# A change to a kernel

A Trainium2 kernel in Tile for eight cores. Each change is traced through the code before it is run; then its result is given, and at the end why.

## The inputs

From the reference program:

~~~python
D_MODEL = 1024
BATCH = 1
SEQ = 1024
DEPTH = 1
CHUNK = 64
D_MIX = D_MODEL
POOL_W = D_MIX // 2
POOL_WINDOWS = (2, 4, 8, 16)
N_POOL = len(POOL_WINDOWS)
POOL_GROUP = POOL_W // N_POOL
ATT_W = D_MIX - POOL_W
N_HEADS = 8
HEAD_DIM = ATT_W // N_HEADS
LEFT_CHUNKS = 8
BAND = (LEFT_CHUNKS + 1) * CHUNK
MAX_REL = 128
N_REL = 2 * MAX_REL + 1
D_FF = 2816
CONV_K = 3
PLE_DIM = 256
IN_COLS = POOL_W + 3 * ATT_W
EPS = 1e-6
kernel_name = "hybrid_pool_chunkattn_convffn_ple"
_drawn_inputs = setup_float32
def setup_float32(seed: int = 0) -> dict:
    key = jax.random.key(0)
    ks = jax.random.split(key, 20)
    f32 = jnp.float32
    nrm = lambda k, shape, s: (jax.random.normal(k, shape, f32) * s).astype(f32)
    return {
        "x": nrm(ks[0], (BATCH, SEQ, D_MODEL), 1.0),
        "p": nrm(ks[1], (DEPTH, BATCH, SEQ, PLE_DIM), 1.0),
        "norm_mix_g": 1.0 + nrm(ks[2], (DEPTH, D_MODEL), 0.02),
        "w_in": nrm(ks[3], (DEPTH, D_MODEL, IN_COLS), D_MODEL ** -0.5),
        "pool_w": nrm(ks[4], (DEPTH, N_POOL, POOL_GROUP, POOL_GROUP), POOL_GROUP ** -0.5),
        "pool_b": nrm(ks[5], (DEPTH, POOL_W), 0.01),
        "pool_scale": 1.0 + nrm(ks[6], (DEPTH, POOL_W), 0.1),
        "rel_bias": nrm(ks[7], (DEPTH, N_HEADS, N_REL), 0.5),
        "w_out": nrm(ks[8], (DEPTH, D_MIX, D_MODEL), 0.5 * D_MIX ** -0.5),
        "norm_ffn_g": 1.0 + nrm(ks[9], (DEPTH, D_MODEL), 0.02),
        "w_up": nrm(ks[10], (DEPTH, D_MODEL, 2 * D_FF), D_MODEL ** -0.5),
        "conv_w": nrm(ks[11], (DEPTH, CONV_K, D_FF), CONV_K ** -0.5),
        "conv_b": nrm(ks[12], (DEPTH, D_FF), 0.01),
        "w_down": nrm(ks[13], (DEPTH, D_FF, D_MODEL), 0.5 * D_FF ** -0.5),
        "norm_ple_g": 1.0 + nrm(ks[14], (DEPTH, D_MODEL), 0.02),
        "w_ple_gate": nrm(ks[15], (DEPTH, D_MODEL, D_MODEL), D_MODEL ** -0.5),
        "b_ple_gate": nrm(ks[16], (DEPTH, D_MODEL), 0.01),
        "w_ple": nrm(ks[17], (DEPTH, PLE_DIM, D_MODEL), 0.5 * PLE_DIM ** -0.5),
        "final_g": 1.0 + nrm(ks[18], (D_MODEL,), 0.02),
    }
def setup_float32(seed=0):
    import zlib
    import numpy as np
    out = dict(_drawn_inputs(seed))
    spreads = {}
    factors = {'norm_mix_g': 8.0,
     'pool_b': 42.288,
     'rel_bias': 3.711,
     'norm_ffn_g': 6.795,
     'conv_b': 39.396,
     'norm_ple_g': 64.0,
     'b_ple_gate': 64.0,
     'final_g': 8.423,
     'p': 2.801,
     'w_ple_gate': 4.211,
     'w_ple': 2.81}
    for name, (base, spread) in spreads.items():
        noise = np.random.default_rng([zlib.crc32(name.encode()), seed]).standard_normal(out[name].shape)
        drawn = base * np.exp(spread * noise) if base else spread * noise
        out[name] = __import__('jax').numpy.asarray(drawn.astype(out[name].dtype))
    for name, factor in factors.items():
        out[name] = (out[name] * factor).astype(out[name].dtype)
    return out
def setup_inputs():
    return {k: jnp.asarray(v).astype(jnp.bfloat16) for k, v in setup_float32(0).items()}
~~~

## The kernel

This version passes the check below.

~~~python
import numpy as np
import ml_dtypes
import concourse.bass as bass
import concourse.tile as tile
from concourse import mybir
from concourse.replica_groups import get_cc_xor_peer_info
BF = mybir.dt.bfloat16
FP = mybir.dt.float16
F32 = mybir.dt.float32
I32 = mybir.dt.int32
ACT = mybir.ActivationFunctionType
ALU = mybir.AluOpType
AX = mybir.AxisListType
EPS = 1e-6
SYNC = mybir.DependencyInfo(mybir.DependencyClass.Sync, mybir.DependencyReason.DATA)
NEG = -1e30
WINDOWS = (2, 4, 8, 16)
def input_shard_spec():
    c8 = ("core_a", "core_b", "hbm")
    return {
        "rel_bias": (None, c8, None),
    }
def _pool_tables():
    tab = np.zeros((8, 128, 3, 128), np.float32)
    tp = np.arange(128)[:, None]
    t = np.arange(128)[None, :]
    for r in range(8):
        win = WINDOWS[r // 2]
        inside = (tp <= t) & (tp > t - win)
        eye = (tp == t).astype(np.float32)
        tab[r, :, 0] = inside / win - eye
        tab[r, :, 1] = ((tp - 128) > t - win) / win
        tab[r, :, 2] = inside / np.minimum(t + 1, win) - eye
    return tab.reshape(8, 128, 384).astype(ml_dtypes.bfloat16)
def _consts():
    c = np.zeros((128, 3, 128), np.float32)
    c[:, 0] = np.eye(128)
    c[:, 1] = np.eye(128)[::-1]
    c[:, 2] = 1.0
    return c.reshape(128, 384).astype(ml_dtypes.bfloat16)
def _aug():
    a = np.zeros((4, 1024), np.float32)
    half = (np.arange(1024) % 128) >= 64
    a[0] = 1.0
    a[1] = np.where(half, -60000.0, 0.0)
    a[2] = 1.0
    a[3] = np.where(half, 0.0, 60000.0)
    return a.astype(np.float16)
def kernel(tc, ins, outs):
    nc = tc.nc
    out = outs[0]
    tab_d = nc.inline_tensor(_pool_tables(), name="pool_tab")
    const_d = nc.inline_tensor(_consts(), name="const_tab")
    aug_d = nc.inline_tensor(_aug(), name="aug_tab")
    ext_d = nc.dram_tensor("ext_bias", [1, 512], BF)
    pid = nc.sync.partition_id()
    me = bass.ds(pid, 1)
    pid2 = nc.scalar.partition_id()
    DMA = nc.sync.dma_start
    DMA2 = nc.scalar.dma_start
    DMA3 = nc.gpsimd.dma_start
    with (
        tc.sbuf_pool(name="sb", bufs=1) as sb,
        tc.sbuf_pool(name="w2", bufs=2) as w2,
        tc.psum_pool(name="pp", bufs=1) as pp,
    ):
        n_ps = [0]
        def ps(shape, dt=F32):
            n_ps[0] += 1
            return pp.tile(shape, dt, name=f"ps{n_ps[0]}", tag="ps", bufs=4)
        def psS(shape, dt=F32):
            n_ps[0] += 1
            return pp.tile(shape, dt, name=f"psS{n_ps[0]}", tag="S", bufs=2)
        big = sb.tile([128, 8192], BF, name="big")
        bigv = big[:].rearrange("p (h k r i) -> p h k r i", h=2, r=8, k=8)
        xs = sb.tile([128, 2, 8, 64], BF, name="xs")
        rB = sb.tile([128, 2, 8, 64], F32, name="rB")
        r2B = sb.tile([128, 8, 64], F32, name="r2B")
        rX = sb.tile([128, 8], F32, name="rX")
        rs_own = sb.tile([128, 2, 64], F32, name="rs_own")
        msend = [sb.tile([128, 8, 64], BF, name=f"msend{h}") for h in range(2)]
        mrecv = [sb.tile([128, 8, 64], BF, name=f"mrecv{h}") for h in range(2)]
        hn = [sb.tile([128, 8, 64], BF, name=f"hn{h}") for h in range(2)]
        gsend = [[sb.tile([128, 8, 64], BF, name=f"gsend{h}{j}") for j in range(3)] for h in range(2)]
        grecv = [[sb.tile([128, 8, 64], BF, name=f"grecv{h}{j}") for j in range(3)] for h in range(2)]
        Wc = sb.tile([128, 8, 1024], BF, name="Wc")
        FN = (128, 128, 128)
        FB = ([0, 2, 5, 8, 11, 13, 16, 19], [1, 3, 6, 9, 12, 14, 17, 20], [None, 4, 7, 10, None, 15, 18, 21])
        shared = [big[:], Wc[:], rB[:], r2B[:], rX[:]] + [m[:] for m in mrecv] + [g[:] for hh in grecv for g in hh]
        with (
            tc.collective(replica_groups=[list(range(8))], shared_outs=shared, sems=28) as cc,
            tc.manual_schedule(),
        ):
            sems = list(cc.sems)
            si = 0
            def after(dma, ins):
                tc.add_manual_dep(dma.ins, ins.ins.name, SYNC, reason="load_order")
                return dma
            def send_all(dst, src, pat):
                nonlocal si
                n = cc.remote_dma_broadcast_einops(dst, src, remote_sem=sems[si], repeat=pat)
                cc.wait_inc(sems[si], n, acquire=[dst])
                si += 1
            def a2a(dst, src):
                nonlocal si
                n = cc.remote_dma_broadcast_einops(dst, src, remote_sem=sems[si], rearrange="R p S i -> S p R i")
                cc.wait_inc(sems[si], n, acquire=[dst])
                si += 1
            def rsqrt(dst, src, x, t):
                nc.vector.tensor_scalar(x, src, 1.0 / 1024, EPS, ALU.mult, ALU.add)
                nc.vector.tensor_scalar(dst.bitcast(I32), x.bitcast(I32), -0.5, float(0x5F3759DF), ALU.mult, ALU.add)
                for _ in range(2):
                    nc.vector.scalar_tensor_tensor(t, dst, -0.5, dst, ALU.mult, ALU.mult)
                    nc.vector.tensor_tensor(t, t, x, ALU.mult)
                    nc.vector.scalar_tensor_tensor(dst, t, 1.5, dst, ALU.add, ALU.mult)
            C3 = 0.375**0.5
            def rsqrt3(dst, src, x, t, between=None):
                nc.vector.tensor_scalar(x, src, 1.0 / 1024, EPS, ALU.mult, ALU.add)
                nc.vector.tensor_scalar(dst.bitcast(I32), x.bitcast(I32), -0.5, float(0x5F3759DF), ALU.mult, ALU.add)
                nc.vector.scalar_tensor_tensor(t, dst, C3, dst, ALU.mult, ALU.mult)
                nc.vector.tensor_tensor(t, t, x, ALU.mult)
                if between is not None:
                    between()
                nc.vector.scalar_tensor_tensor(t, t, -10.0 / 3.0 * C3, t, ALU.add, ALU.mult)
                return nc.vector.scalar_tensor_tensor(dst, t, 1.875, dst, ALU.add, ALU.mult)
            def bc(col, n=64):
                return col.unsqueeze(2).to_broadcast([128, col.shape[-1], n])
            warm = sb.tile([128, 2], F32, name="warm")
            nc.vector.memset(warm[:], 0.0)
            wz = w2.tile([128, 640], BF, name="wz", tag="PT", bufs=4)
            nc.vector.memset(wz[:], 0.0)
            nc.scalar.activation(warm[:, 0:1], warm[:, 1:2], ACT.Exp)
            QT = sb.tile([128, 1024], FP, name="QT")
            KTn = sb.tile([128, 1024], FP, name="KTn")
            KTf = sb.tile([128, 1024], FP, name="KTf", tag="ktf")
            sc = sb.tile([128, 1], BF, name="sc")
            nc.gpsimd.memset(sc[:], 1.0)
            nc.vector.memset(QT[64:128, :], 0.0)
            nc.vector.memset(KTf[64:128, :], 0.0)
            nc.vector.memset(KTn[64:128, :], 0.0)
            def warm_pe(n):
                z = ps([128, 512])
                for _ in range(n):
                    nc.tensor.matmul(z[:], lhsT=wz[:, 0:128], rhs=wz[:, 0:512], start=True, stop=True)
            DMA3(ext_d[0:1, 0:128], ins["rel_bias"][0, :, 129:257])
            rb = ins["rel_bias"][0, :, 256:257]
            DMA3(ext_d[0:1, 128:256].unsqueeze(2), bass.AP(tensor=rb.tensor, offset=rb.offset, ap=[[1, 1], [0, 128], [1, 1]]))
            cst = sb.tile([128, 384], BF, name="cst")
            DMA2(cst[:], const_d[:])
            ident, anti, ones = cst[:, 0:128], cst[:, 128:256], cst[:, 256:384]
            x_own = sb.tile([128, 1024], BF, name="x_own", tag="x_own")
            xv = ins["x"][0].rearrange("(h r t) d -> h r t d", h=2, r=8)
            DMA(x_own[0:64, :], xv[0, me].rearrange("o t d -> (o t) d"))
            DMA2(x_own[64:128, :], xv[1, bass.ds(pid2, 1)].rearrange("o t d -> (o t) d"))
            prm = sb.tile([8, 128], BF, name="prm")
            DMA2(prm[:], ins["norm_mix_g"].rearrange("o (k c) -> (o k) c", c=128))
            prmc = sb.tile([32, 128], BF, name="prmc")
            cvr = sb.tile([4, 384], BF, name="cvr")
            wqk = sb.tile([128, 8, 128], BF, name="wqk", tag="wqk")
            wvu = sb.tile([128, 8, 64], BF, name="wvu")
            wi = ins["w_in"][0].rearrange("(k p) c -> p k c", p=128)
            def load_in(dst, base, eng=DMA, p=pid):
                return eng(dst, wi[:, :, bass.ds(p * 64 + base, 64)])
            load_in(wqk[:, :, 0:64], 512)
            load_in(wqk[:, :, 64:128], 1024)
            load_in(wvu[:], 1536)
            wug = sb.tile([128, 8, 128], BF, name="wug")
            pwo = sb.tile([128, 64], BF, name="pwo")
            wqkf = sb.tile([128, 8, 128], FP, name="wqkf", tag="wqkf")
            wvuf = sb.tile([128, 8, 128], FP, name="wvuf", tag="wvuf")
            ltab = sb.tile([128, 3, 128], BF, name="ltab")
            H = sb.tile([128, 2, 128], BF, name="H")
            rsrc = ins["rel_bias"][0, :, 1:2]
            hsrc = ext_d[0:1, 0:256]
            DMA(H[:, 1, :], bass.AP(tensor=rsrc.tensor, offset=rsrc.offset, ap=[[1, 128], [1, 128]]))
            DMA(H[:, 0, :], bass.AP(tensor=hsrc.tensor, offset=0, ap=[[1, 128], [1, 128]]))
            gts = sb.tile([128, 3, 1032], BF, name="gts")
            DMA3(QT[64:66, :], aug_d[0:2, :])
            DMA3(KTf[64:66, :], aug_d[2:4, :])
            DMA3(sc[64:65, 0:1], ins["rel_bias"][0, :, 256:257])
            nc.gpsimd.memset(gts[:, :, 0:8], 0.0)
            for i, n in enumerate(["norm_ffn_g", "norm_ple_g"]):
                DMA3(prmc[8 * i : 8 * i + 8, :], ins[n].rearrange("o (k c) -> (o k) c", c=128))
            DMA3(prmc[16:24, :], ins["final_g"].rearrange("(k c) -> k c", c=128))
            identf = sb.tile([128, 128], F32, name="identf", tag="identf")
            nc.vector.tensor_copy(identf[:], ident)
            warm_pe(8)
            xT = ps([128, 8, 128], BF)
            for k in range(8):
                nc.tensor.transpose(xT[:, k, :], x_own[:, 128 * k : 128 * k + 128], ident)
            sqx = w2.tile([128, 1024], BF, name="sqx", tag="ct")
            ss = sb.tile([128, 2], F32, name="ss")
            nc.scalar.activation(sqx[:, 0:512], x_own[:, 0:512], ACT.Square, accum_out=ss[:, 0:1])
            nc.vector.scalar_tensor_tensor(sqx[:, 512:1024], x_own[:, 512:1024], 1.0, x_own[:, 512:1024], ALU.mult, ALU.mult, accum_out=ss[:, 1:2])
            for q in range(2):
                c = slice(4 * q, 4 * q + 4)
                wx = nc.vector.tensor_copy(xs[:, 0, c], xT[:, c, 0:64])
                send_all(bigv[:, 0, c], xs[:, 0, c], "R p k i -> S p k R i")
            rst1 = sb.tile([128, 1], F32, name="rst1")
            rsx1 = sb.tile([128, 1], F32, name="rsx1")
            rstd1 = sb.tile([128, 1], F32, name="rstd1")
            rstt1 = sb.tile([128, 1], F32, name="rstt1")
            prmT = sb.tile([128, 64], F32, name="prmT")
            gmix = prmT[:, 0:8]
            gffn, gple, gfin = prmT[:, 16:24], prmT[:, 24:32], prmT[:, 32:40]
            tpg = ps([128, 64], BF)
            nc.tensor.transpose(tpg[:, 0:8], prm[:], ident[0:8, 0:8])
            warm_pe(9)
            nc.scalar.copy(prmT[:, 0:8], tpg[:, 0:8])
            for k in range(5):
                nc.scalar.activation(wqkf[:, k, :], wqk[:, k, :], ACT.Copy, scale=gmix[:, k : k + 1])
            nc.vector.tensor_tensor(rst1[:], ss[:, 0:1], ss[:, 1:2], ALU.add)
            rsqrt(rstd1[:], rst1[:], rsx1[:], rstt1[:])
            send_all(rX[:], rstd1[:], "R p i -> S p (R i)")
            rsb = sb.tile([128, 128], F32, name="rsb", tag="rsb")
            nc.vector.tensor_copy(rsb[:], rstd1[:].to_broadcast([128, 128]))
            prs = ps([128, 128])
            nc.tensor.transpose(prs[:], rsb[:], identf[:])
            nc.vector.tensor_copy(rs_own[:].rearrange("p h i -> p (h i)"), prs[:])
            nc.scalar.copy(xs[:, 1], xT[:, :, 64:128])
            send_all(rB[:, 0], rs_own[:, 0], "R p i -> S p R i")
            send_all(bigv[:, 1], xs[:, 1], "R p k i -> S p k R i")
            send_all(rB[:, 1], rs_own[:, 1], "R p i -> S p R i")
            nc.vector.tensor_tensor(wqkf[:, 5:8, :], wqk[:, 5:8, :], bc(gmix[:, 5:8], 128), ALU.mult)
            wf = nc.vector.tensor_tensor(wvuf[:, :, 64:128], wvu[:], bc(gmix), ALU.mult)
            nc.vector.tensor_scalar(QT[64:66, :], QT[64:66, :], sc[64:66, 0:1], None, ALU.mult)
            nc.gpsimd.memset(H[0:64, 1, 0:64], NEG)
            after(DMA(wug[:], wi[:, :, bass.ds((pid // 2) * 128, 128)]), wf)
            DMA(pwo[:], ins["pool_w"][0, bass.ds(pid // 2, 1), :, bass.ds((pid % 2) * 64, 64)].rearrange("o c d -> (o c) d"))
            DMA(ltab[:].rearrange("p a b -> p (a b)"), tab_d[me].rearrange("o p f -> (o p) f"))
            wuT = sb.tile([128, 8, 128], BF, name="wuT", tag="wuT")
            def u_turn():
                tpu = ps([128, 8, 128], BF)
                for k in range(8):
                    nc.tensor.transpose(tpu[:, k, :], wug[:, k, :], ident)
                nc.scalar.copy(wuT[:], tpu[:])
            def u_fold():
                pwu = ps([128, 8, 64])
                for k in range(8):
                    nc.tensor.matmul(pwu[:, k, :], lhsT=wuT[:, k, :], rhs=pwo[:], start=True, stop=True)
                nc.vector.tensor_tensor(wvuf[:, :, 0:64], pwu[:], bc(gmix), ALU.mult)
            psb = sb.tile([128, 2], BF, name="psb")
            colS = sb.tile([128, 1], F32, name="colS")
            colB = sb.tile([128, 1], F32, name="colB")
            for i, n in enumerate(["pool_scale", "pool_b"]):
                DMA(psb[0:64, i : i + 1], ins[n][:, bass.ds(pid * 64, 64)].rearrange("o (c u) -> (o c) u", u=1))
            DMA(cvr[0:3, :], ins["conv_w"][0, :, bass.ds((pid * 11 // 4) * 128, 384)])
            DMA(cvr[3:4, :], ins["conv_b"][:, bass.ds((pid * 11 // 4) * 128, 384)])
            def load_wc(i, w=None):
                p, c = i % 2, slice(512 * (i // 2), 512 * (i // 2) + 512)
                d = DMA(Wc[64 * p : 64 * p + 64, :, c], ins["w_out"][0, 512 * p : 512 * p + 512, c].rearrange("(r p) d -> p r d", p=64))
                if w is not None:
                    after(d, w)
            for i in range(3):
                load_wc(i)
            nc.gpsimd.memset(colS[64:128], 1.0)
            nc.gpsimd.memset(colB[64:128], 0.0)
            vu = sb.tile([128, 8, 128], BF, name="vu", tag="vu")
            rcol = sb.tile([128, 8], F32, name="rcol")
            def qk_mm(h, ks=range(8), pq=None):
                if pq is None:
                    pq = ps([128, 512])
                for k in ks:
                    nc.tensor.matmul(pq[:], lhsT=wqkf[:, k, :], rhs=bigv[:, h, k], start=(k == 0), stop=(k == 7))
                return pq
            def qk_out(h, pq):
                cols = slice(512 * h, 512 * h + 512)
                rv = rB[:, h].rearrange("p r i -> p (r i)")
                for e in range(2):
                    c = slice(512 * h + 256 * e, 512 * h + 256 * e + 256)
                    i = slice(256 * e, 256 * e + 256)
                    nc.vector.scalar_tensor_tensor(QT[0:64, c], pq[0:64, i], 0.125, rv[0:64, i], ALU.mult, ALU.mult)
                    nc.vector.tensor_tensor(KTn[0:64, c], pq[64:128, i], rv[64:128, i], ALU.mult)
                nc.gpsimd.tensor_copy(KTf[0:64, cols], KTn[0:64, cols])
            def vu_mm(h, e):
                pvu = ps([128, 4, 64])
                for t in range(4):
                    for k in range(8):
                        nc.tensor.matmul(pvu[:, t, :], lhsT=bigv[:, h, k, 2 * t : 2 * t + 2, :].rearrange("p r i -> p (r i)"), rhs=wvuf[:, k, 64 * e : 64 * e + 64], start=(k == 0), stop=(k == 7))
                return pvu
            def row_cols():
                v = rX[:].rearrange("p (b e) -> p b e", e=2)
                for h in range(2):
                    for e in range(2):
                        nc.gpsimd.tensor_copy(rcol[64 * e : 64 * e + 64, 4 * h : 4 * h + 4], v[64 * h : 64 * h + 64, :, e])
            def vu_out(h, e, pvu):
                nc.vector.tensor_tensor(vu[:, 4 * h : 4 * h + 4, 64 * e : 64 * e + 64], pvu[:], bc(rcol[:, 4 * h : 4 * h + 4]), ALU.mult)
            st = [dict() for _ in range(8)]
            def scores(t):
                b0 = max(0, 4 - t)
                q = slice(128 * t, 128 * t + 128)
                S = psS([128, 1024])
                st[t].update(S=S, b0=b0, n=640 - 128 * b0)
                for b in range(b0, 5):
                    kb = t - 4 + b
                    ks = slice(128 * kb, 128 * kb + 128)
                    o = S[:, 128 * b : 128 * b + 128]
                    if b == 0:
                        nc.tensor.matmul(o, lhsT=QT[:, q], rhs=KTf[:, ks], start=True, stop=True)
                    elif b < 3:
                        nc.tensor.matmul(o, lhsT=QT[0:65, q], rhs=KTf[0:65, ks], start=True, stop=True)
                    else:
                        nc.tensor.matmul(o, lhsT=QT[:, q], rhs=KTn[:, ks], start=True, stop=False)
                        nc.tensor.matmul(o, lhsT=H[:, b - 3, :], rhs=anti, start=False, stop=True)
            def soft_max(t):
                d = st[t]
                Sv = d["S"][:, 128 * d["b0"] : 640]
                nm = w2.tile([128, 1], F32, name="nm", tag="nm", bufs=3)
                nc.vector.tensor_reduce(nm[:], Sv, AX.X, ALU.max, negate=True)
                d["nm"] = nm
            def soft_exp(t):
                d = st[t]
                if "nm" not in d:
                    soft_max(t)
                Sv = d["S"][:, 128 * d["b0"] : 640]
                nm = d["nm"]
                d["P"] = w2.tile([128, 640], BF, name="P", tag="P", bufs=3)
                d["sm"] = w2.tile([128, 1], F32, name="sm", tag="sm", bufs=3)
                nc.scalar.activation(d["P"][:, : d["n"]], Sv, ACT.Exp, bias=nm[:, 0:1], accum_out=d["sm"][:, 0:1])
            def soft_norm(t):
                d = st[t]
                rs = w2.tile([128, 1], F32, name="rs", tag="rs")
                nc.vector.reciprocal(rs[:], d["sm"][:])
                nc.vector.tensor_scalar(d["P"][:, : d["n"]], d["P"][:, : d["n"]], rs[:, 0:1], None, ALU.mult)
            def flip(t):
                d = st[t]
                n = d["n"]
                pt = ps([128, 640], BF)
                PT = w2.tile([128, 640], BF, name="PT", tag="PT", bufs=4)
                d["PT"] = PT
                for b in range(n // 128):
                    nc.tensor.transpose(pt[:, 128 * b : 128 * b + 128], d["P"][:, 128 * b : 128 * b + 128], ident)
                d["cp"] = (pt, PT, n)
            def flip_copy(t):
                pt, PT, n = st[t]["cp"]
                if t in (0, 2, 3, 5, 7):
                    nc.scalar.copy(PT[:, :n], pt[:, :n])
                else:
                    nc.vector.tensor_copy(PT[:, :n], pt[:, :n])
            def values(t):
                d = st[t]
                nb = d["n"] // 128
                po = ps([128, 128])
                d["po"] = po
                nc.tensor.matmul(po[0:64, :], lhsT=vu[:, t, 0:64], rhs=ltab[:, 2 if t == 0 else 0, :], start=True, stop=(t == 0))
                if t > 0:
                    nc.tensor.matmul(po[0:64, :], lhsT=vu[:, t - 1, 0:64], rhs=ltab[:, 1, :], start=False, stop=True)
                for b in range(nb):
                    nc.tensor.matmul(po[64:128, :], lhsT=vu[:, t - nb + 1 + b, 64:128], rhs=d["PT"][:, 128 * b : 128 * b + 128], start=(b == 0), stop=(b == nb - 1))
            def values_out(t):
                h, tt = divmod(t, 4)
                return nc.scalar.activation(msend[h][:, 2 * tt : 2 * tt + 2, :].rearrange("p s i -> p (s i)"), st[t]["po"][:], ACT.Identity, bias=colB[:, 0:1], scale=colS[:, 0:1])
            mx = [dict(), dict()]
            def mix_mm(h, i):
                pm = ps([128, 4, 64])
                mx[h]["pm", i] = pm
                for o in range(4):
                    oc = 128 * (4 * i + o)
                    for r in range(8):
                        nc.tensor.matmul(pm[:, o, :], lhsT=Wc[:, r, oc : oc + 128], rhs=mrecv[h][:, r, :], start=(r == 0), stop=(r == 7))
            def mix_res(h, i, between=None, arg=None):
                c = slice(4 * i, 4 * i + 4)
                if i == 0:
                    mx[h]["hr"] = sb.tile([128, 8, 64], F32, name=f"hr{h}")
                    mx[h]["sq"] = w2.tile([128, 8, 64], BF, name="sq", tag="sq")
                    if h == 1:
                        mx[h]["hg"] = w2.tile([128, 8, 64], F32, name="hg", tag="th", bufs=1)
                hr, sq = mx[h]["hr"], mx[h]["sq"]
                nc.vector.tensor_tensor(hr[:, c], mx[h]["pm", i][:], xs[:, h, c], ALU.add)
                if between is not None:
                    between(arg)
                if h == 0:
                    wh = nc.vector.tensor_tensor(hn[0][:, c], hr[:, c], bc(gffn[:, c]), ALU.mult)
                    send_all(bigv[:, 0, c], hn[0][:, c], "R p k i -> S p k R i")
                    load_up(2 + i, wh)
                    if i == 1:
                        load_ple(wh)
                else:
                    nc.gpsimd.tensor_tensor(mx[h]["hg"][:, c], hr[:, c], bc(gffn[:, c]), ALU.mult)
                nc.scalar.activation(sq[:, c], hr[:, c], ACT.Square)
            def mix_sum(h):
                pn = ps([128, 64])
                mx[h]["pn"] = pn
                for k in range(8):
                    nc.tensor.matmul(pn[:], lhsT=ones, rhs=mx[h]["sq"][:, k, :], start=(k == 0), stop=(k == 7))
            def mix_norm(h, between=None):
                x = w2.tile([128, 64], F32, name="rsx", tag="rsx")
                t = w2.tile([128, 64], F32, name="rst", tag="rst")
                rstd = w2.tile([128, 64], F32, name="rstd", tag="rstd")
                r2 = rsqrt3(rstd[:], mx[h]["pn"][:], x[:], t[:], between)
                if h == 0:
                    send_all(r2B[:], rstd[:], "R p i -> S p R i")
                    return
                w = nc.vector.tensor_tensor(hn[h][:], mx[h]["hg"][:], rstd[:].unsqueeze(1).to_broadcast([128, 8, 64]), ALU.mult)
                send_all(bigv[:, h], hn[h][:], "R p k i -> S p k R i")
                return w
            wple = sb.tile([128, 2, 1024], BF, name="wple")
            p_own = sb.tile([128, 256], BF, name="p_own", tag="p_own")
            pT = sb.tile([128, 2, 128], BF, name="pT", tag="pT")
            pl = sb.tile([128, 2, 8, 64], F32, name="pl")
            def ple_t():
                tp = ps([128, 2, 128], BF)
                for k in range(2):
                    nc.tensor.transpose(tp[:, k, :], p_own[:, 128 * k : 128 * k + 128], ident)
                nc.vector.tensor_copy(pT[:], tp[:])
            plps = []
            def ple_mm(h):
                plps.append(ps([128, 8, 64]))
                for o in range(8):
                    for k in range(2):
                        nc.tensor.matmul(plps[h][:, o, :], lhsT=wple[:, k, 128 * o : 128 * o + 128], rhs=pT[:, k, 64 * h : 64 * h + 64], start=(k == 0), stop=(k == 1))
            def ple_out():
                for h in range(2):
                    nc.scalar.mul(pl[:, h], plps[h][:], 0.5)
            wg = sb.tile([128, 8, 384], BF, name="wg")
            wv = sb.tile([128, 8, 384], BF, name="wv")
            wu = ins["w_up"][0].rearrange("(k p) f -> p k f", p=128)
            wd = sb.tile([128, 22, 1024], BF, name="wd")
            wds = ins["w_down"][0].rearrange("(b p) d -> p b d", p=128)
            wpg = [None, None]
            pv = ins["p"][0, 0].rearrange("(h r t) d -> h r t d", h=2, r=8)
            def load_ple(w):
                for h in range(2):
                    after(DMA(p_own[64 * h : 64 * h + 64, :], pv[h, me].rearrange("o t d -> (o t) d")), w)
                DMA(wple[:], ins["w_ple"][0].rearrange("(k p) d -> p k d", p=128))
            def load_up(i, w=None):
                t, e, c = ((wg, 0, slice(0, 4)), (wg, 0, slice(4, 8)), (wv, 1, slice(0, 4)), (wv, 1, slice(4, 8)))[i]
                d = DMA(t[:, c], wu[:, c, bass.ds((pid * 11 // 4) * 128 + 2816 * e, 384)])
                if w is not None:
                    after(d, w)
            def load_wd(i, ins_):
                if i == 0:
                    after(DMA(wd[:, 0:2, :], wds[:, 0:2, :]), ins_)
                if i == 3:
                    after(DMA(wd[:, 3:13:3, :], wds[:, 3:13:3, :]), ins_)
                bs = (slice(2, 12, 3), slice(13, 20, 3), None, slice(14, 21, 3), slice(4, 11, 3), slice(15, 22, 3))[i]
                after(DMA(wd[:, bs, :], wds[:, bs, :]), ins_)
            def load_gate(i, ins_):
                wpg[i] = sb.tile([128, 4, 1024], BF, name=f"wpg{i}", tag=f"w8{i}")
                after(DMA(wpg[i][:], ins["w_ple_gate"][0, 512 * i : 512 * i + 512].rearrange("(k p) d -> p k d", p=128)), ins_)
            load_up(0)
            q0 = qk_mm(0)
            row_cols()
            v0 = vu_mm(0, 1)
            qk_out(0, q0)
            nc.gpsimd.tensor_copy(colS[0:64], psb[0:64, 0:1])
            nc.gpsimd.tensor_tensor(colB[0:64], psb[0:64, 0:1], psb[0:64, 1:2], ALU.mult)
            cvT = sb.tile([128, 3, 4], F32, name="cvT")
            dg = sb.tile([128, 8, 128], BF, name="dg", tag="wqk")
            def params():
                tpr = ps([128, 64], BF)
                tpc = ps([128, 3, 4], BF)
                nc.tensor.transpose(tpr[:, 0:24], prmc[0:24, :], ident[0:24, 0:24])
                nc.vector.tensor_copy(prmT[:, 16:40], tpr[:, 0:24])
                for j in range(3):
                    nc.tensor.transpose(tpc[0 : FN[j], j, :], cvr[0:4, 128 * j : 128 * j + FN[j]], ident[0:4, 0:4])
                nc.vector.tensor_copy(cvT[:], tpc[:])
            scores(0)
            scores(1)
            soft_exp(0)
            soft_exp(1)
            vu_out(0, 1, v0)
            soft_norm(0)
            scores(2)
            soft_exp(2)
            flip(0)
            flip_copy(0)
            soft_norm(1)
            scores(3)
            soft_exp(3)
            flip(1)
            flip_copy(1)
            q1 = qk_mm(1)
            soft_norm(2)
            soft_norm(3)
            flip(2)
            flip_copy(2)
            flip(3)
            flip_copy(3)
            qk_out(1, q1)
            u_turn()
            v1 = vu_mm(1, 1)
            scores(4)
            soft_exp(4)
            u_fold()
            scores(5)
            soft_max(5)
            vu_out(1, 1, v1)
            u0 = vu_mm(0, 0)
            soft_exp(5)
            vu_out(0, 0, u0)
            soft_norm(4)
            for t in range(4):
                values(t)
                w3 = values_out(t)
            load_wc(3, w3)
            load_up(1)
            a2a(mrecv[0][:], msend[0][:])
            u1 = vu_mm(1, 0)
            vu_out(1, 0, u1)
            scores(6)
            soft_max(6)
            params()
            mix_mm(0, 0)
            soft_exp(6)
            flip(4)
            soft_norm(5)
            flip_copy(4)
            scores(7)
            mix_res(0, 0, soft_norm, 6)
            soft_max(7)
            mix_mm(0, 1)
            flip(5)
            flip_copy(5)
            soft_exp(7)
            values(4)
            values_out(4)
            flip(6)
            mix_res(0, 1)
            flip_copy(6)
            soft_norm(7)
            values(5)
            values_out(5)
            values(6)
            values_out(6)
            upd = {}
            def up_mm(h, j, es=range(2), ks=range(8)):
                f = FN[j]
                if (h, j) not in upd:
                    upd[h, j] = psS([128, 2, 512])
                for e in es:
                    for k in ks:
                        nc.tensor.matmul(upd[h, j][0:f, e, :], lhsT=(wg, wv)[e][:, k, 128 * j : 128 * j + f], rhs=bigv[:, h, k], start=(k == 0), stop=(k == 7))
            def up_gate(h, j):
                f = FN[j]
                pu = upd[h, j]
                o = 8 + 512 * h
                ct = w2.tile([128, 512], F32, name="ct", tag="ct")
                val = pu[0:f, 1, :]
                if h == 0:
                    rv = r2B[0:f].rearrange("p r i -> p (r i)")
                    ev = nc.vector.tensor_tensor(gts[0:f, j, o : o + 512], pu[0:f, 0, :], rv, ALU.mult)
                    vs = w2.tile([128, 512], F32, name="vs", tag="vs")
                    val = vs[0:f]
                    nc.vector.tensor_tensor(val, pu[0:f, 1, :], rv, ALU.mult)
                    nc.scalar.activation(ct[0:f], gts[0:f, j, o : o + 512], ACT.Identity, bias=cvT[0:f, j, 3:4], scale=cvT[0:f, j, 2:3])
                else:
                    ev = nc.scalar.copy(gts[0:f, j, o : o + 512], pu[0:f, 0, :])
                    nc.scalar.activation(ct[0:f], pu[0:f, 0, :], ACT.Identity, bias=cvT[0:f, j, 3:4], scale=cvT[0:f, j, 2:3])
                    if j == 0:
                        val = w2.tile([128, 512], F32, name="vs", tag="vs")[0:f]
                        nc.vector.tensor_copy(val, pu[0:f, 1, :])
                return ev, ct, val
            def up_conv(h, j, ct, val):
                f = FN[j]
                o = 8 + 512 * h
                nc.vector.scalar_tensor_tensor(ct[0:f], gts[0:f, j, o - 1 : o + 511], cvT[0:f, j, 1:2], ct[0:f], ALU.mult, ALU.add)
                nc.vector.scalar_tensor_tensor(ct[0:f], gts[0:f, j, o - 2 : o + 510], cvT[0:f, j, 0:1], ct[0:f], ALU.mult, ALU.add)
                ge = w2.tile([128, 512], F32, name="ge", tag="ge")
                nc.scalar.activation(ge[0:f], ct[0:f], ACT.Gelu)
                return ge
            def up_send(h, j, ge, val):
                f = FN[j]
                nc.vector.tensor_tensor(gsend[h][j][0:f].rearrange("p s i -> p (s i)"), ge[0:f], val, ALU.mult)
                a2a(grecv[h][j][0:f], gsend[h][j][0:f])
            bgz = None
            for h in range(2):
                for j in range(3):
                    if (h, j) == (1, 0):
                        ple_mm(0)
                        ple_mm(1)
                    if (h, j) == (0, 0):
                        up_mm(0, 0, (0,), range(4))
                        flip(7)
                        flip_copy(7)
                        mix_sum(0)
                        up_mm(0, 0, (1,), range(4))
                        values(7)
                        w7 = values_out(7)
                        a2a(mrecv[1][:], msend[1][:])
                        load_wd(0, w7)
                        load_wd(1, w7)
                        mix_norm(0)
                        nc.scalar.activation(warm[:, 0:1], warm[:, 1:2], ACT.Gelu)
                        up_mm(0, 0, ks=range(4, 8))
                    elif (h, j) != (0, 1):
                        up_mm(h, j)
                    if (h, j) == (0, 0):
                        mix_mm(1, 0)
                        mix_mm(1, 1)
                    if (h, j) == (1, 0):
                        ple_out()
                    ev, ct, val = up_gate(h, j)
                    if (h, j) == (0, 0):
                        mix_res(1, 0)
                        mix_res(1, 1)
                    ge = up_conv(h, j, ct, val)
                    if (h, j) != (0, 0):
                        up_send(h, j, ge, val)
                    i = 3 * h + j
                    if i == 0:
                        bgz = sb.tile([128, 1024], BF, name="bgz", tag="ktf")
                        nc.gpsimd.memset(bgz[:], 0.0)
                        up_mm(0, 1, (0,))
                        mix_sum(1)
                        ple_t()
                        hn1 = mix_norm(1)
                        up_send(0, 0, ge, val)
                        up_mm(0, 1, (1,))
                        nc.gpsimd.tensor_tensor(dg[:], ident.unsqueeze(1).to_broadcast([128, 8, 128]), bc(gfin, 128), ALU.mult)
                        load_wd(3, hn1)
                        DMA(bgz[0:1, :], ins["b_ple_gate"][:])
                    elif 1 < i < 4:
                        load_wd(i + 2, ev)
                    elif i >= 4:
                        load_gate(i - 4, ev)
            dn = [dict(), dict()]
            mhalf = sb.tile([128, 1], F32, name="mhalf")
            nc.gpsimd.memset(mhalf[:], -0.5)
            def down_mm(h, j, os):
                if "pd" not in dn[h]:
                    if h == 0:
                        pd = ps([128, 8, 64])
                        dn[h]["pd"] = [pd[:, 0:4, :], pd[:, 4:8, :]]
                    else:
                        dn[h]["pd"] = [psS([128, 4, 64])[:] for _ in range(2)]
                pd = dn[h]["pd"]
                for o in os:
                    for r, b in enumerate(FB[j]):
                        if b is None:
                            continue
                        nc.tensor.matmul(
                            pd[o // 4][:, o % 4, :],
                            lhsT=wd[:, b, 128 * o : 128 * o + 128],
                            rhs=grecv[h][j][:, r, :],
                            start=(j == 0 and o % (8 - 4 * h) == 0 and r == 0),
                            stop=(j == 2 and o % (8 - 4 * h) == 7 - 4 * h and r == 7),
                            skip_group_check=True,
                        )
            HALF = (slice(0, 4), slice(4, 8))
            def down_out(h):
                h2 = sb.tile([128, 8, 64], F32, name=f"h2{h}", tag=("wqkf", "wvuf")[h])
                sq = w2.tile([128, 8, 64], BF, name="sq", tag="sq")
                hp = w2.tile([128, 8, 64], BF, name="hp", tag="hp")
                dn[h].update(h2=h2, sq=sq, hp=hp)
                parts = HALF
                for c in parts:
                    i = c.start // 4
                    nc.vector.tensor_tensor(h2[:, c], dn[h]["pd"][i][:, c.start - 4 * i : c.stop - 4 * i], mx[h]["hr"][:, c], ALU.add)
                    nc.scalar.activation(sq[:, c], h2[:, c], ACT.Square)
                    if c.start == 0:
                        nc.vector.tensor_tensor(hp[:, c], h2[:, c], bc(gple[:, c]), ALU.mult)
                c = HALF[1]
                nc.vector.tensor_tensor(hp[:, c], h2[:, c], bc(gple[:, c]), ALU.mult)
                if h == 1:
                    h2p = w2.tile([128, 2, 64], F32, name="h2p", tag="h2p", bufs=1)
                    dn[h]["h2p"] = h2p
                    nc.gpsimd.tensor_tensor(h2p[:], h2[:, 6:8], pl[:, h, 6:8], ALU.add)
            def down_norm(h):
                pn = ps([128, 64])
                for k in range(8):
                    if h == 0 and k == 4:
                        down_mm(1, 0, range(4, 8))
                    nc.tensor.matmul(pn[:], lhsT=ones, rhs=dn[h]["sq"][:, k, :], start=(k == 0), stop=(k == 7))
                x = w2.tile([128, 64], F32, name="rsx", tag="rsx")
                t = w2.tile([128, 64], F32, name="rst", tag="rst")
                rstd = w2.tile([128, 64], F32, name="rstd", tag="rstd")
                rsqrt3(rstd[:], pn[:], x[:], t[:])
                sd = w2.tile([128, 64], BF, name="sd", tag="sd")
                nc.vector.tensor_tensor(sd[:], x[:], rstd[:], ALU.mult)
                dn[h].update(rstd=rstd, sd=sd)
            def gate_mm(h, kh, oh):
                if "pg" not in dn[h]:
                    dn[h]["pg"] = [ps([128, 4, 64]) for _ in range(2)]
                pg = dn[h]["pg"][oh]
                for o in range(4):
                    for k in range(4):
                        oc = 128 * (4 * oh + o)
                        nc.tensor.matmul(pg[:, o, :], lhsT=wpg[kh][:, k, oc : oc + 128], rhs=dn[h]["hp"][:, 4 * kh + k, :], start=(kh == 0 and o == 0 and k == 0), stop=False, skip_group_check=True)
            def gate_bias(h, oh):
                for o in range(4):
                    oc = 128 * (4 * oh + o)
                    nc.tensor.matmul(dn[h]["pg"][oh][:, o, :], lhsT=bgz[:, oc : oc + 128], rhs=dn[h]["sd"][:], start=False, stop=(o == 3), skip_group_check=True)
            def gate_elem(h):
                d = dn[h]
                z = w2.tile([128, 8, 64], F32, name="th", tag="th", bufs=1)
                hb = w2.tile([128, 8, 64], BF, name="hb", tag="hb")
                sq = w2.tile([128, 8, 64], BF, name="sq", tag="sq")
                d.update(hb=hb, sqf=sq)
                for oh, c in enumerate(HALF):
                    nc.vector.tensor_tensor(z[:, c], d["pg"][oh][:], d["rstd"][:].unsqueeze(1).to_broadcast([128, 4, 64]), ALU.mult)
                    nc.scalar.activation(z[:, c], z[:, c], ACT.Tanh, scale=0.5)
                if h == 1:
                    nc.gpsimd.tensor_tensor(z[:, 6:8], z[:, 6:8], pl[:, h, 6:8], ALU.mult)
                    nc.gpsimd.tensor_tensor(hb[:, 6:8], z[:, 6:8], d["h2p"][:], ALU.add)
                for c in (HALF[0], slice(4, 6)) if h == 1 else HALF:
                    nc.vector.scalar_tensor_tensor(z[:, c], z[:, c], 1.0, pl[:, h, c], ALU.add, ALU.mult)
                    nc.vector.tensor_tensor(hb[:, c], d["h2"][:, c], z[:, c], ALU.add)
                for c in HALF:
                    nc.scalar.activation(sq[:, c], hb[:, c], ACT.Square)
            def gate_fin_mm(h):
                d = dn[h]
                sl = slice(64 * h, 64 * h + 64)
                pn = ps([128, 1])
                pot = psS([128, 2, 512])
                po = [pot[:, q] for q in range(2)]
                d.update(pn=pn, po=po)
                for q in range(2):
                    for k in range(4 * q, 4 * q + 4):
                        nc.tensor.matmul(po[k // 4][sl, 128 * (k % 4) : 128 * (k % 4) + 128], lhsT=d["hb"][:, k, :], rhs=dg[:, k, :], start=True, stop=True)
                    for k in range(4 * q, 4 * q + 4):
                        nc.tensor.matmul(pn[sl, :], lhsT=d["sqf"][:, k, :], rhs=ones[:, 0:1], start=(k == 0), stop=(k == 7))
            def gate_fin(h, pieces):
                sl = slice(64 * h, 64 * h + 64)
                pn, po = dn[h]["pn"], dn[h]["po"]
                rf = sb.tile([128, 1], F32, name=f"rf{h}")
                xv_ = sb.tile([128, 1], F32, name=f"xv{h}")
                nc.vector.tensor_scalar(xv_[sl], pn[sl, :], 1.0 / 1024, EPS, ALU.mult, ALU.add)
                nc.gpsimd.tensor_tensor(rf[sl], xv_[sl], mhalf[sl], ALU.pow)
                fin = Wc[:]
                ov = out[0].rearrange("(h r t) d -> h t r d", h=2, r=8)
                w = 1024 // pieces
                cols = [slice(w * c, w * c + w) for c in range(pieces)]
                if h == 0:
                    for q in range(2):
                        nc.scalar.activation(fin[sl, 0, 512 * q : 512 * q + 512], po[q][sl, :], ACT.Copy, scale=rf[sl, 0:1])
                else:
                    for e in range(2):
                        cs = slice(256 * e, 256 * e + 256)
                        nc.scalar.activation(fin[sl, 0, cols[e]], po[0][sl, cs], ACT.Copy, scale=rf[sl, 0:1])
                        nc.vector.tensor_scalar(fin[sl, 0, cols[2 + e]], po[1][sl, cs], rf[sl, 0:1], None, ALU.mult)
                    cols = [cols[i] for i in (0, 2, 1, 3)]
                to_root(fin, sl, cols)
                for i, cs in enumerate(cols):
                    (DMA, DMA2)[i % 2 == 0 and h == 1](ov[h][:, :, cs], fin[sl, :, cs])
            def to_root(fin, sl, cols):
                nonlocal si
                ss_ = sems[si : si + len(cols)]
                si += len(cols)
                for arm in tc.SwitchCoreId([mybir.EngineType.Pool], n=512):
                    r = arm.logical % 8
                    root = arm.logical - r
                    if r:
                        peer = get_cc_xor_peer_info(arm.logical, r, node_id_4=arm.node_id_4)
                        for s_, cs in zip(ss_, cols):
                            cc.remote_dma(
                                fin[sl, r, cs],
                                fin[sl, 0, cs],
                                remote_sem=s_,
                                pid=peer.peer_pid,
                                routing_id=peer.peer_routing_id,
                                dma_engine_mask=peer.peer_dma_mask,
                            )
                    else:
                        total = sum(get_cc_xor_peer_info(root + q, q, node_id_4=arm.node_id_4).peer_dma_mask.bit_count() for q in range(1, 8))
                        for s_, cs in zip(ss_, cols):
                            cc.wait_inc(s_, total, acquire=[fin[sl, 1:8, cs]])
            O8 = range(8)
            for j in range(3):
                down_mm(0, j, O8)
            down_out(0)
            down_mm(1, 0, range(4))
            down_norm(0)
            for kh in range(2):
                for oh in range(2):
                    gate_mm(0, kh, oh)
            gate_bias(0, 0)
            gate_bias(0, 1)
            gate_elem(0)
            down_mm(1, 1, O8)
            down_mm(1, 2, O8)
            down_out(1)
            gate_fin_mm(0)
            gate_fin(0, 1)
            down_norm(1)
            gate_mm(1, 0, 0)
            gate_mm(1, 0, 1)
            gate_mm(1, 1, 0)
            gate_mm(1, 1, 1)
            gate_bias(1, 0)
            gate_bias(1, 1)
            gate_elem(1)
            gate_fin_mm(1)
            gate_fin(1, 4)
~~~

## The check

Each version is built for the chip and then run in the instruction-level simulator with its race detector on. The run must end, and the outputs must be finite and agree with the reference within bounds. A version can fail by a data race, a semaphore race, a deadlock, NaN or inf, wrong values, a read of memory that it has not written, or a refusal by the build. The simulator fills memory that was never written with NaN and refuses most reads of bytes that still belong to an earlier tile. Tile gives a tile its slot at its first write; tiles of one tag take their slots in the order in which the code first writes them, while other ready work may be reordered; a deadlock over slots is found when the kernel is built. The race detector takes semaphore waits and drains, with what follows from them, as order. Queue order serves between TensorE's matmuls and transposes, except in the row-tile case below; on another engine it does not order a compute instruction's write after an earlier compute instruction's read, whatever the distance. It also counts as data races, when nothing orders them, two engines on one PSUM bank and 32-partition quadrant, reads included; two matmuls from different row tiles of one tiling mode into one bank and quadrant; and two Pool instructions in which different Q7 cores both read or both write the same 16 partitions, the cores being counted from each operand's start partition. A wait on an engine's compute instruction covers its earlier compute instructions. Most reads of SBUF or PSUM bytes last written under another tensor's name are refused, padding included.

## Change 1, to the kernel above

~~~diff
--- before.py
+++ after.py
@@ -233,7 +233,8 @@
                 tpu = ps([128, 8, 128], BF)
                 for k in range(8):
                     nc.tensor.transpose(tpu[:, k, :], wug[:, k, :], ident)
-                nc.scalar.copy(wuT[:], tpu[:])
+                nc.scalar.copy(wuT[:, 0:4], tpu[:, 0:4])
+                nc.vector.tensor_copy(wuT[:, 4:8], tpu[:, 4:8])
             def u_fold():
                 pwu = ps([128, 8, 64])
                 for k in range(8):
@@ -251,7 +252,7 @@
                 d = DMA(Wc[64 * p : 64 * p + 64, :, c], ins["w_out"][0, 512 * p : 512 * p + 512, c].rearrange("(r p) d -> p r d", p=64))
                 if w is not None:
                     after(d, w)
-            for i in range(3):
+            for i in range(4):
                 load_wc(i)
             nc.gpsimd.memset(colS[64:128], 1.0)
             nc.gpsimd.memset(colB[64:128], 0.0)
@@ -263,15 +264,14 @@
                 for k in ks:
                     nc.tensor.matmul(pq[:], lhsT=wqkf[:, k, :], rhs=bigv[:, h, k], start=(k == 0), stop=(k == 7))
                 return pq
-            def qk_out(h, pq):
-                cols = slice(512 * h, 512 * h + 512)
+            def qk_out(h, pq, es=range(2)):
                 rv = rB[:, h].rearrange("p r i -> p (r i)")
-                for e in range(2):
+                for e in es:
                     c = slice(512 * h + 256 * e, 512 * h + 256 * e + 256)
                     i = slice(256 * e, 256 * e + 256)
                     nc.vector.scalar_tensor_tensor(QT[0:64, c], pq[0:64, i], 0.125, rv[0:64, i], ALU.mult, ALU.mult)
                     nc.vector.tensor_tensor(KTn[0:64, c], pq[64:128, i], rv[64:128, i], ALU.mult)
-                nc.gpsimd.tensor_copy(KTf[0:64, cols], KTn[0:64, cols])
+                    nc.gpsimd.tensor_copy(KTf[0:64, c], KTn[0:64, c])
             def vu_mm(h, e):
                 pvu = ps([128, 4, 64])
                 for t in range(4):
@@ -284,7 +284,12 @@
                     for e in range(2):
                         nc.gpsimd.tensor_copy(rcol[64 * e : 64 * e + 64, 4 * h : 4 * h + 4], v[64 * h : 64 * h + 64, :, e])
             def vu_out(h, e, pvu):
-                nc.vector.tensor_tensor(vu[:, 4 * h : 4 * h + 4, 64 * e : 64 * e + 64], pvu[:], bc(rcol[:, 4 * h : 4 * h + 4]), ALU.mult)
+                es = slice(64 * e, 64 * e + 64)
+                if h == 0:
+                    nc.vector.tensor_tensor(vu[:, 0:4, es], pvu[:], bc(rcol[:, 0:4]), ALU.mult)
+                else:
+                    for t in range(4, 8):
+                        nc.scalar.activation(vu[:, t, es], pvu[:, t - 4, :], ACT.Copy, scale=rcol[:, t : t + 1])
             st = [dict() for _ in range(8)]
             def scores(t):
                 b0 = max(0, 4 - t)
@@ -438,7 +443,6 @@
             def load_gate(i, ins_):
                 wpg[i] = sb.tile([128, 4, 1024], BF, name=f"wpg{i}", tag=f"w8{i}")
                 after(DMA(wpg[i][:], ins["w_ple_gate"][0, 512 * i : 512 * i + 512].rearrange("(k p) d -> p k d", p=128)), ins_)
-            load_up(0)
             q0 = qk_mm(0)
             row_cols()
             v0 = vu_mm(0, 1)
@@ -459,43 +463,45 @@
             scores(1)
             soft_exp(0)
             soft_exp(1)
+            soft_norm(0)
             vu_out(0, 1, v0)
-            soft_norm(0)
             scores(2)
             soft_exp(2)
+            soft_norm(1)
+            q1 = qk_mm(1)
             flip(0)
             flip_copy(0)
-            soft_norm(1)
-            scores(3)
-            soft_exp(3)
             flip(1)
             flip_copy(1)
-            q1 = qk_mm(1)
+            scores(3)
+            qk_out(1, q1, (0,))
+            soft_max(3)
+            u_turn()
+            soft_exp(3)
             soft_norm(2)
-            soft_norm(3)
+            v1 = vu_mm(1, 1)
             flip(2)
             flip_copy(2)
+            qk_out(1, q1, (1,))
+            u_fold()
+            scores(4)
+            soft_exp(4)
+            soft_norm(3)
+            scores(5)
+            soft_max(5)
+            u0 = vu_mm(0, 0)
             flip(3)
             flip_copy(3)
-            qk_out(1, q1)
-            u_turn()
-            v1 = vu_mm(1, 1)
-            scores(4)
-            soft_exp(4)
-            u_fold()
-            scores(5)
-            soft_max(5)
-            vu_out(1, 1, v1)
-            u0 = vu_mm(0, 0)
-            soft_exp(5)
             vu_out(0, 0, u0)
             soft_norm(4)
             for t in range(4):
                 values(t)
                 w3 = values_out(t)
-            load_wc(3, w3)
+            load_up(0, w3)
             load_up(1)
             a2a(mrecv[0][:], msend[0][:])
+            soft_exp(5)
+            vu_out(1, 1, v1)
             u1 = vu_mm(1, 0)
             vu_out(1, 0, u1)
             scores(6)
~~~

### Trace

1. The hunks, in order.
   - `u_turn`: the evacuation of `tpu` (one PSUM bank, tag `ps`) into `wuT` is split, 0:4 on ScalarE and 4:8 on VectorE.
   - `load_wc`: four loads up front, so `Wc` quarter 3 loses its wait on `w3`.
   - `qk_out`: gains `es`, and the Pool copy into `KTf` is now per 256 columns.
   - `vu_out`: h=1 becomes four ScalarE Copy activations scaled by `rcol`.
   - The early `load_up(0)` goes and returns as `load_up(0, w3)`.
   - The main sequence is reordered. It touches tags `ps` (4), `S` (2), `P`, `nm`, `sm` (3) and `PT` (4), and moves `q1`, `v1`, `u0`, `soft_exp(5)` and `vu_out(1, 1, v1)`.

2. `u_turn`. `tpu` is [128,8,128] BF16, 2 KiB, one bank. `nc.scalar.copy(wuT[:, 0:4], tpu[:, 0:4])` and `nc.vector.tensor_copy(wuT[:, 4:8], tpu[:, 4:8])` read one bank in all quadrants. Is that a bank conflict? The Trainium skill's PSUM page says two different engines on one bank and quadrant collide, two readers included. Tile, however, serializes any same-bank pair of two engines within a tensor, and both reads name `tpu`, so the second waits for the first. The `wuT` halves are disjoint and together cover k = 0..7, which `u_fold` reads. BF16 reads of PSUM are legal on both engines. The suspicion closes.

3. `load_wc(3)`. For i=3, p=1 and c=512:1024, so the target is `Wc[64:128, :, 512:1024]`. The four loads cover both partition halves and both column halves. `w3` was a load-order dependency. The first reader is `mix_mm(0, 0)`, which Tile orders by data. Remote writes into `Wc` come only from `to_root`, at the end. No earlier tile sits in `Wc`, because its pool name is unique.

4. `load_up(0, w3)`. It writes `wg[:, 0:4]`. The first reader is `up_mm(0, 0, (0,), range(4))`, far later. `w3` is the result of `values_out(3)`, bound before the call. Could the sync queue block something `w3` needs? The DMAs for `wug`, `pwo`, `ltab`, `psb`, `cvr` and all of `Wc` are issued earlier. Later ones are `load_up(1)`, the FFN and PLE weights, `p_own` and outputs, none of which feeds `values(0..3)`.

5. `qk_out`. For h=1, e=0, c is 512:768; for e=1, 768:1024. Which scores read these? `scores(3)` uses columns up to 511. `scores(4)` uses queries 512:640 and `scores(5)` 640:768, with keys no higher. `scores(6)` needs 768:896. Both parts are traced before `scores(4)`. `KTf` is copied after `KTn` from the same slice, and both Pool copies start at partition 0 with disjoint columns, so each Q7 core keeps its own 16 partitions. `q1` is last read by the e=1 part.

6. `vu_out` h=1. `nc.scalar.activation(vu[:, t, es], pvu[:, t - 4, :], ACT.Copy, scale=rcol[:, t : t + 1])` reads fp32 PSUM, writes BF16 SBUF, and takes a [128,1] fp32 scale, which the Trainium skill's ScalarE page allows as a pointer operand. t=4 reads `pvu[:, 0]`, t=7 reads `pvu[:, 3]`, matching the old slice. `row_cols` wrote all of `rcol` earlier, columns 4:8 for h=1. Readers: `values(4)` is the first to need `vu[:, 4]`, and both h=1 evacuations precede it. `values(0..3)` need only `vu[:, 0:4]`, from `vu_out(0, 1, v0)` and `vu_out(0, 0, u0)`, both earlier.

7. Tag `S`. S0 and S1 are freed by exp 0 and 1; S2 takes the first and S3 the second. S4 waits for exp 2, and S5 for exp 3, both traced earlier. S6 waits for exp 4, and S7 for exp 5, which is traced before `scores(6)`. No exp waits on a later score tile.

8. Tag `P`, three slots. P3 needs `flip(0)`, P4 needs `flip(1)`, P5 needs `flip(2)`, P6 needs `flip(3)`; each flip is traced before that exp. `nm` 3, 4, 5 reuse tiles whose exps 0, 1, 2 have passed. `sm` 3, 4, 5 follow norms 0, 1, 2. `PT`: `wz` then PT0 to PT3; PT3 can take the slot of `wz`, whose last matmuls are in the second `warm_pe`. PT4 follows `values(0..3)`.

9. Tag `ps`, four slots. First writes run: q0, v0, q1, pt0, pt1, tpu, v1, pt2, pwu, u0, pt3, po0, po1, po2, po3, u1. `v1` is the suspect: its last reader, `vu_out(1, 1, v1)`, now comes after `values_out(3)`. If slots rotated strictly, pt3 would want v1's slot. `flip(3)` would then wait for a ScalarE read queued behind `values_out(3)`, which needs `values(3)` behind `flip(3)` on TensorE. That would be a cycle. Does Tile rotate? Its scheduler allocates slots from the free pool, so a pinned tile occupies one slot and the other three circulate.

10. The free-pool count. At v1, q1 is still live, pt0 and pt1 have their copies traced, and tpu has its two. At pt2: q1, v1 live. At pwu: q1 is released, v1 and pt2's slot at most. At u0: v1, with pwu's reader traced. At pt3: v1, u0. At po0: v1 alone unreleased, and each po has its ScalarE reader traced before the next values call. At u1: v1 has been read. At most three slots hold tiles with untraced readers, so a slot is always obtainable through earlier instructions.

11. Cross-engine cycles. TensorE: scores 2, q1, flips 0 and 1, scores 3, u_turn, v1, flip 2, u_fold, scores 4 and 5, u0, flip 3, values. VectorE: norm 1, flip copy 1, qk part 0, max 3, half of `wuT`, norm 2, qk part 1, fold, max 4, norm 3, max 5, `vu_out(0, 0, u0)`, norm 4. ScalarE: flip copy 0, half of `wuT`, exp 3, flip copy 2, exp 4, flip copy 3, values_out, exp 5, then `vu_out(1, 1, v1)`. Each consumer's producer is earlier in the trace, so no cycle forms. `q1` ahead of `flip(0)` waits on `bigv[:, 1]`, whose sends every core issued before any score.

12. Remote reuse. The sends of `hn[0]` overwrite `bigv[:, 0]` on peers. A sender gets there through `mrecv[0]`, which needs every peer's `a2a` of `msend[0]`. That follows `values(0..3)`, which need `vu_out(0, 0, u0)`, and so every reader q0, v0, u0 of `bigv[:, 0]`. For `bigv[:, 1]`, `mrecv[1]` needs `values(7)`, after q1, v1 and u1 on TensorE. The order of the calls that take `sems[si]` is unaltered, so each semaphore keeps its use.

13. Weighing. No operand is illegal, no bytes lack a writer, and values are algebraically unchanged. The riskiest access is the late read of `v1` in `vu_out(1, 1, v1)`, which pins a `ps` slot across eight later tiles; allocation from the free pool closes it. Next is the shared bank of `tpu`, closed by Tile's same-bank serialization. The forecast is a pass, with a slot deadlock at build the residual risk.

Verdict before the run: it passes the check (chance of passing: 80 in 100).

### Result

The version passed the check.

## Why change 1 passed

A near version read memory that it had not written, or went out of bounds:

~~~text
concourse.bass_interp.WorkerFailure: Worker process crashed during simulation: 1 (exit code 1), 2 (exit code 1), 3 (exit code 1), 4 (exit code 1), 5 (exit code 1), 6 (exit code 1), 7 (exit code 1), 8 (exit code 1)
Worker 1 raised RuntimeError: Attempt to read data for sbuf tensor KTf_144 (id: 35) accessed memory that's partially uninitialized
(The other workers' errors are in this exception's `raised`, and on stderr.)
~~~

From that version to this one:

~~~diff
--- before.py
+++ after.py
@@ -272,6 +272,5 @@
                     nc.vector.scalar_tensor_tensor(QT[0:64, c], pq[0:64, i], 0.125, rv[0:64, i], ALU.mult, ALU.mult)
                     nc.vector.tensor_tensor(KTn[0:64, c], pq[64:128, i], rv[64:128, i], ALU.mult)
-                    if h == 0 or e == 1:
-                        nc.gpsimd.tensor_copy(KTf[0:64, c], KTn[0:64, c])
+                    nc.gpsimd.tensor_copy(KTf[0:64, c], KTn[0:64, c])
             def vu_mm(h, e):
                 pvu = ps([128, 4, 64])
~~~

The place that could most easily have broken is the split copy into `KTf` in `qk_out`. The old code copied all 512 columns of a half at once, through `cols`. The new copy uses the 256-column slice `c`, so to cover the same columns it must run for both values of `e`. The passing version has `nc.gpsimd.tensor_copy(KTf[0:64, c], KTn[0:64, c])` inside the loop without a condition: `qk_out(1, q1, (0,))` fills columns 512:768 and `qk_out(1, q1, (1,))` fills 768:1024.

The near version guards that line with `if h == 0 or e == 1:`. For h=1, e=0 nothing is copied, and the e=1 copy still covers only 768:1024. Rows 0:64 of columns 512:768 then have no writer; the memset covers only `KTf[64:128, :]`. Its message names `KTf_144` as partially uninitialized.

The message does not name the reader. It is likely `scores(6)`: at b=2, kb=4 and the operand `KTf[0:65, ks]` covers columns 512:640. `scores(7)` reads kb=4 and kb=5 as well.

The deciding rule, that every byte of `KTf` that is read must have been written, comes from the check and the message; the coverage comes from the code. In the passing version both calls stand before `scores(4)`.

On a chip. No chip run of this version is shown, and a pass in the simulator leaves that open.

The trace in hindsight. The deciding step is 5: its slices 512:768 and 768:1024, with `KTf` "copied after `KTn` from the same slice", give the full coverage, though it does not list the readers of `KTf`.

Step 3 is false in one place: after naming columns 512:1024 it says "The first reader is `mix_mm(0, 0)`". With i=0, oc runs over columns 0:512; the first reader of 512:1024 is `mix_mm(0, 1)`. The ordering by data still holds.

The pass settles, for the build, the doubt in steps 9, 10 and 13 about `v1` holding a `ps` slot over eight later tiles, and for the simulator the split read of `tpu`.

To carry over. When a whole-width copy is split into slices inside a loop, check that the slices actually executed still cover every column that a later read uses, and name that first read.
